# A change to a kernel

A Trainium2 kernel in raw Bass. Each change is traced through the code before it is run; then its result is given, and at the end why.

## The inputs

From the reference program:

~~~python
D_MODEL = 1024
BATCH = 1
SEQ = 256
DEPTH = 2
EPS = 1e-6
BLOCK_Q = 128
D_FF = 2816
GLA_HEADS = 4
GLA_DK = 64
GLA_DV = 128
GLA_GATE_RANK = 16
GLA_GATE_NORMALIZER = 16.0
GLA_CHUNK = 64
FOX_HEADS = 8
FOX_DH = 64
DSA_HEADS = 16
DSA_DH = 64
DSA_LATENT = 256
IDX_HEADS = 8
IDX_DIM = 64
TOPK_MAX = 256
T5_BUCKETS = 32
T5_MAX_DIST = 128
N_EVEN = (DEPTH + 1) // 2
N_ODD = DEPTH // 2
EVEN_SIZES = (GLA_HEADS * GLA_DK, GLA_HEADS * GLA_DK, GLA_HEADS * GLA_DV, GLA_HEADS * GLA_DV, GLA_GATE_RANK,
              FOX_HEADS * FOX_DH, FOX_HEADS * FOX_DH, FOX_HEADS * FOX_DH, FOX_HEADS)
ODD_SIZES = (DSA_HEADS * DSA_DH, DSA_LATENT, IDX_HEADS * IDX_DIM, IDX_DIM, IDX_HEADS)
D_IN_EVEN = sum(EVEN_SIZES)
D_IN_ODD = sum(ODD_SIZES)
EVEN_SPLITS = tuple(int(v) for v in np.cumsum(EVEN_SIZES)[:-1])
ODD_SPLITS = tuple(int(v) for v in np.cumsum(ODD_SIZES)[:-1])
D_MIX_EVEN = GLA_HEADS * GLA_DV + FOX_HEADS * FOX_DH
D_MIX_ODD = DSA_HEADS * DSA_DH
N_HEADS = 8
def setup_inputs(seed=0):
    out = dict(first_inputs(seed))
    for name, value in second_inputs(seed + 1).items():
        if name != "x":
            out[name + "_2"] = value
    return out
def setup_inputs(seed=0):
    import zlib
    import numpy as np
    out = dict(_drawn_inputs(seed))
    spreads = {}
    factors = {'gla_b_gate': 5.069,
     'gla_norm_g': 3.243,
     'mla_kv_norm_g': 8.0,
     'final_norm_g': 2.691,
     'conv_dw_b_2': 7.91,
     'conv_ln_g_2': 26.032,
     'conv_ln_b_2': 24.769}
    for name, (base, spread) in spreads.items():
        noise = np.random.default_rng([zlib.crc32(name.encode()), seed]).standard_normal(out[name].shape)
        drawn = base * np.exp(spread * noise) if base else spread * noise
        out[name] = __import__('jax').numpy.asarray(drawn.astype(out[name].dtype))
    for name, factor in factors.items():
        out[name] = (out[name] * factor).astype(out[name].dtype)
    return out
~~~

## The kernel

This version passes the check below. Parts that the changes do not touch are left out, as marked.

~~~python
import math
from contextlib import ExitStack
import numpy as np
import concourse.bass as bass
from concourse import mybir
ALU = mybir.AluOpType
ACT = mybir.ActivationFunctionType
AX = mybir.AxisListType
F32 = mybir.dt.float32
F32R = mybir.dt.float32r
I32 = mybir.dt.int32
U32 = mybir.dt.uint32
P = 128
T = 256
TB = T // P
D = 1024
KT = D // P
FF = 2816
FF_STEPS = FF // 256
# ... lines 20 to 34 left out
ROT = HD // 4
# ... lines 36 to 41 left out
ADA_PER_FFN = 12
V_NORM, V_FINAL, V_GLA, V_MLA, V_MIXG, V_MIXB, V_FFNG, V_FFNB = 0, 48, 56, 57, 59, 75, 91, 107
V_DWB, V_CLNG, V_CLNB, V_C, V_ADA = 0, 8, 16, 24, 32
# ... lines 45 to 49 left out
def constants():
# ... lines 51 to 55 left out
    half = ROT // 2
    freq = np.zeros((P, 1), np.float32)
    turn = np.zeros((P, P), np.float32)
# ... lines 59 to 64 left out
class Signal:
    def __init__(self, sem):
        self.sem, self.first, self.times, self.total = sem, {}, {}, 0
    def plan(self, stage, times):
        self.first[stage], self.times[stage] = self.total, times
        self.total += times
    def at(self, stage, n=None):
        return self.first[stage] + (self.times[stage] if n is None else n)
def shifted(value, turn, per_turn):
    return value if turn is None else turn * per_turn + value
def build(nc, A, out, upto=None):
# ... lines 76 to 78 left out
    def signal(name):
        return Signal(ctx.enter_context(nc.semaphore(name)))
# ... lines 81 to 90 left out
    base, n_chunks = {}, 0
    for kind, s in STAGES:
        base[s] = n_chunks
# ... lines 94 to 99 left out
    xh = sb("xh", [P, KT, T], F32R)
    xl = sb("xl", [P, KT, T], F32R)
    hh = sb("hh", [P, 3, 512], F32R)
    hl = sb("hl", [P, 3, 512], F32R)
    root = sb("root", [P, T])
    rstd = sb("rstd", [P, T])
    ident = sb("ident", [P, P])
    ones = sb("ones", [P, P])
    vecT = sb("vecT", [P, 4, P])
# ... lines 109 to 120 left out
    csil = sb("csil", [P, KT])
    arena = sb("arena", [P, ARENA])
    class Carver:
        def __init__(self, at=0):
            self.at = at
        def take(self, size, pattern=None, **sizes):
            v = arena[:, self.at:self.at + size]
            self.at += size
            assert self.at <= ARENA, self.at
            return v.rearrange(pattern, **sizes) if pattern else v
    c = Carver()
# ... lines 132 to 137 stand in the diff
    pj = c.take(12 * 512, "p (n t) -> p n t", n=12)
    glow = c.take(T)
    at_z = c.at
    zs, za, gk = c.take(2 * T), c.take(2 * T), c.take(2 * T)
    fz, fa, fsum = c.take(T), c.take(T), c.take(T)
    gs = c.take(2 * T, "p (m t) -> p m t", m=2)
    at_e = c.at
    eg, eng = c.take(2 * T), c.take(2 * T)
# ... lines 146 to 156 left out
    osq, oroot, orstd = Carver(at_z).take(4 * T), Carver(at_e).take(4 * T), Carver(at_k).take(4 * T)
    c = Carver(ARENA - ATT)
# ... lines 159 to 161 left out
    c = Carver(7 * 512)
# ... lines 163 to 189 left out
    cosT, sinT, turn = c.take(T), c.take(T), c.take(P)
# ... lines 191 to 193 left out
    c = Carver(9 * 1024)
# ... lines 195 to 197 left out
    c = Carver(9 * 1024)
# ... lines 199 to 201 left out
    bank = [ctx.enter_context(nc.psum_tensor(f"bank{i}", [P, 512], F32)) for i in range(8)]
# ... lines 203 to 207 left out
    chunk_used = signal("chunk_used")
# ... lines 209 to 213 left out
    vec_made = signal("vec_made")
    x_ready = signal("x_ready")
    sq_made = signal("sq_made")
    stat_made = signal("stat_made")
    root_made = signal("root_made")
    rstd_made = signal("rstd_made")
    xn_made = signal("xn_made")
    xh_made = signal("xh_made")
# ... lines 222 to 227 stand in the diff
    hl_made = signal("hl_made")
    proj_out = signal("proj_out")
    wsm_loaded = signal("wsm_loaded")
    small_made = signal("small_made")
    gla_pe = signal("gla_pe")
    gla_act = signal("gla_act")
    gla_dve = signal("gla_dve")
    bias_stored = signal("bias_stored")
# ... lines 236 to 252 left out
    csil_made = signal("csil_made")
# ... lines 254 to 265 left out
    cln_pe = signal("cln_pe")
    cln_act = signal("cln_act")
    cln_dve = signal("cln_dve")
    merged = signal("merged")
    y_out = signal("y_out")
    cen_made = signal("cen_made")
    ln_made = signal("ln_made")
    out_made = signal("out_made")
# ... lines 274 to 279 stand in the diff
        x_of[s] = xstage
        if kind == "rms":
# ... lines 282 to 288 stand in the diff
                x_ready.plan(s, KT)
                xstage = s
        if kind == "even":
            proj_out.plan(s, 12)
            xh_made.plan(s, 1 + 4)
            xl_made.plan(s, 1 + 4)
            x_ready.plan(s, 4)
            xstage = s
            heads_of[s] = 8
        if kind == "odd":
            proj_out.plan(s, 7)
            xh_made.plan(s, 8)
            xl_made.plan(s, 8)
            x_ready.plan(s, 4)
            xstage = s
            heads_of[s] = 16
        if kind == "mod":
            for g in (xn_made, xh_made, xl_made):
                g.plan(s, KT)
        if kind == "mix":
            heads_of[s] = 8
            proj_out.plan(s, 18)
            glu_made.plan(s, 1)
            conv_made.plan(s, CONV_K * 2)
            for g, n in ((rope_pe, 4), (rope_dve, 4), (ao_made, 4), (cln_pe, 2), (cln_act, 3 + CT), (cln_dve, 1 + CT),
                         (xh_made, 1 + CT + 4), (xl_made, 1 + CT + 4), (merged, 4), (y_out, 4), (x_ready, 4)):
                g.plan(s, n)
            xstage = s
        if kind == "ln":
            for g, n in ((stat_made, 2), (root_made, 2), (cen_made, 4), (sq_made, 4), (rstd_made, 1), (ln_made, KT), (x_ready, KT)):
                g.plan(s, n)
            xstage = s
        if kind == "sq":
            y_out.plan(s, 4)
        if s in heads_of:
            for g in (score_made, ns_made, p_made, pn_made, pt_made, pt_out, pv_made):
                g.plan(s, heads_of[s])
        if kind in ("ffn", "sq"):
            steps = FF_STEPS if kind == "ffn" else FF2_STEPS
# ... lines 328 to 333 stand in the diff
            xstage = s
    def xr(stage, k):
        src = x_of[stage]
        return x_ready.at(src, k + 1 if x_ready.times[src] == KT else k // 2 + 1)
    XL_FIRST = {"even": 1, "odd": 0}
    X_TILE = {"even": 4, "odd": 0, "mix0": 0, "mix1": 0}
    def flat(v):
        return v.rearrange("p k t -> p (k t)")
    def vec(tile, row):
        return vecT[:, tile, row:row + 1]
# ... lines 344 to 366 left out
    def half(h):
# ... lines 368 to 394 left out
    def acc_ready(eng, s, q):
        if q < 3:
            eng.wait_ge(acc_made.sem, acc_made.at(s, q + 1))
        else:
            eng.wait_ge(chunk_used.sem, base[s] + CHUNKS_OF[KIND[s]])
# ... lines 400 to 402 left out
    ADA_OF = {f"ffn{i}": divmod(i * ADA_PER_FFN, 24) for i in range(4)}
# ... lines 404 to 409 left out
    def _(sp):
# ... lines 411 to 435 left out
        def load(c, src, view, turn=None, per_turn=0):
            if c >= RING:
                sp.wait_ge(lo_made.sem, shifted(c - RING + 1, turn, per_turn))
# ... lines 439 to 443 left out
        def sp_ffn(s):
            n_in, steps, body, _ = ffn_shape(s)
# ... lines 446 to 452 left out
            def step(i, st, turn):
                c = c0 + (0 if st == 0 else n_in + (n_in + 1) * (st - 1))
                per = (n_in + 1) * body
# ... lines 456 to 465 left out
            def with_ada(i, st, turn):
# ... lines 467 to 471 left out
                if s in ADA_OF and st == 1:
                    if s != "ffn0":
                        sp.wait_ge(x_ready.sem, x_ready.at(x_of[s]))
# ... lines 475 to 490 left out
        def sp_odd_small():
            sp.wait_ge(x_ready.sem, x_ready.at("even"))
# ... lines 493 to 497 left out
        def sp_odd(s):
            for n, col in enumerate(ODD_COLS):
# ... lines 500 to 506 left out
                if n == 5:
                    sp.wait_ge(ada_made.sem, ada_made.at("ffn2"))
# ... lines 509 to 540 left out
    def _(pool):
# ... lines 542 to 561 left out
        for at in (0, 256):
# ... lines 563 to 581 left out
        def pool_ada(s):
            first, c0 = n_step[0], ada_summed.at(s, 0)
            per_chunk = 3
            pool.wait_ge(csil_made.sem, 1)
            if s != "ffn0":
                pool.wait_ge(ada_turned.sem, int(s[3:]))
            with pool.Fori(0, ADA_PER_FFN // 2) as g:
                for slot in range(2):
# ... lines 590 to 594 left out
                    pool.tensor_tensor(tiles, tiles, csil[:, :].unsqueeze(2).broadcast_to((P, KT, T)), ALU.mult).then_inc(pool_step.sem, 1)
# ... lines 596 to 618 left out
        def pool_mix(s):
# ... lines 620 to 624 left out
            with pool.Fori(0, (CONV_K - 1) // 2) as g:
                for b in range(2):
                    w = vecT[:, 2 + l, bass.ds(g * (2 * CT) + ((1 + b) * CT + 2), 2)].unsqueeze(2).broadcast_to((P, 2, T))
                    pool.tensor_tensor(ptmp[:, b, :, :], hpad[:, 2:4, bass.ds(g * 2 + (1 + b), T)], w, ALU.mult).then_inc(pool_step.sem, 1)
# ... lines 629 to 642 left out
    def _(pe):
# ... lines 644 to 666 left out
        def pe_table():
            pe.wait_ge(const_made.sem, N_CONST)
            pe.wait_ge(table_loaded.sem, 16 * 2)
            pe.wait_ge(root_made.sem, 1)
            pe.matmul(bank[STAT][0:16, 0:BIAS_COLS], bt[0:32, 0:16], bt[0:32, 16:16 + BIAS_COLS], start=True,
                      stop=True).then_inc(setup_pe.sem, 1)
        def pe_rms(s):
            for k in range(KT):
                pe.wait_ge(sq_made.sem, sq_made.at(s, k + 1))
                last = pe.matmul(bank[STAT][:, 0:T], ones[:, :], xn[:, k, :], start=(k == 0), stop=(k == KT - 1))
            last.then_inc(stat_made.sem, 1)
        def pe_ffn(s, moving):
            n_in, steps, body, bufs = ffn_shape(s)
            c0 = base[s]
            def down(c, i, st, turn):
                pe.wait_ge(lo_made.sem, shifted(c + 1, turn, (n_in + 1) * body))
                pe.wait_ge(hl_made.sem, shifted(hl_made.at(s, n_in * (st + 1)), turn, n_in * body))
                final = st == steps - 1
                for k, m in [(k, m) for m in range(KT) for k in range(2)] if final else [(k, m) for k in range(2) for m in range(KT)]:
# ... lines 686 to 688 left out
                    last = three(o, a, b, hh[:, st % bufs, mv], hl[:, st % bufs, mv],
                                 start=(st == 0 and k == 0 and m % 2 == 0),
                                 stop=(final and k == 1), skip_group_check=True)
                    if final and k == 1 and m % 2 == 1 and m < KT - 1:
                        last.then_inc(acc_made.sem, 1)
                last.then_inc(chunk_used.sem, 1)
            def up_sq(c, st, turn, per):
                o = bank[4 + st % 3]
                pe.wait_ge(lo_made.sem, shifted(c + 1, turn, per))
                if st >= 2:
                    pe.wait_ge(act_made.sem, shifted(act_made.at(s, st - 2), turn, body))
                for f, k in [(f, k) for f in range(2) for k in range(KT)] if st > 0 else [(f, k) for k in range(KT) for f in range(2)]:
                    if st == 0 and f == 0:
                        pe.wait_ge(xl_made.sem, xl_made.at(moving, k + 1))
                    last = three(o[:, f * T:(f + 1) * T], *tile_of(c, k, f, T), xh[:, k, :], xl[:, k, :],
                                 start=(k == 0 and f == 0) if st == 0 else (k == 0), stop=(k == KT - 1), skip_group_check=True)
                last.then_inc(chunk_used.sem, 1)
            def step(i, st, turn):
                c = c0 + (0 if st == 0 else n_in + (n_in + 1) * (st - 1))
                per = (n_in + 1) * body
                if n_in == 1:
                    up_sq(c, st, turn, per)
                    if st > 0:
# ... lines 712 to 718 stand in the diff
                    for f, k in tiles:
                        if st == 0 and half == 0 and f == 0:
                            pe.wait_ge(xl_made.sem, xl_made.at(moving, k + 1))
                        last = three(bank[4 + f][:, half * T:(half + 1) * T], *tile_of(c + half, k, f, T),
                                     xh[:, k, :], xl[:, k, :], start=(k == 0), stop=(k == KT - 1))
# ... lines 724 to 732 stand in the diff
            pe.wait_ge(lo_made.sem, c + 1)
            for k in range(KT):
                pe.wait_ge(xl_made.sem, xl_made.at(moving, k + 1))
                for m in range(2):
                    last = three(bank[2][:, m * T:(m + 1) * T], *tile_of(c, k, m, T), xh[:, k, :], xl[:, k, :],
                                 start=(k == 0 and m == 0), stop=(k == KT - 1), skip_group_check=True)
            last.then_inc(chunk_used.sem, 1)
        def pe_chunk(s, n, c, tokens_out):
# ... lines 741 to 743 left out
            for m in range(2):
                for k in range(KT):
                    o = bank[2 + n % 2][:, m * T:(m + 1) * T]
                    if tokens_out:
                        tok = slice(m * P, (m + 1) * P)
                        col = slice(k * T, (k + 1) * T)
                        last = three(o, xh[:, k, tok], xl[:, k, tok], wh[:, c % RING, col], wl[:, c % RING, col],
                                     start=(k == 0), stop=(k == KT - 1))
                    else:
                        last = three(o, *tile_of(c, k, m, T), xh[:, k, :], xl[:, k, :], start=(k == 0), stop=(k == KT - 1))
            last.then_inc(chunk_used.sem, 1)
        def ready(s, k):
            return {"mix": 1 + CT + 1 + k // 2, "even": 1 + max(0, k - 3), "odd": k + 1}[KIND[s]]
        def pe_out(s, c0):
# ... lines 758 to 760 left out
            for ks in (range(0, 4), range(4, KT)):
                for j in range(2):
                    for m in range(2):
                        for k in ks:
                            pe.wait_ge(xl_made.sem, xl_made.at(s, ready(s, k)))
                            last = three(bank[2 + j][:, m * T:(m + 1) * T], *tile_of(c0 + j, k, m, T), xh[:, k, :], xl[:, k, :],
                                         start=(k == 0 and m == 0), stop=(k == KT - 1), skip_group_check=True)
                    if ks[0] > 0:
                        last.then_inc(chunk_used.sem, 1)
            for j in range(2, 4):
                c = c0 + j
                pe.wait_ge(lo_made.sem, c + 1)
                if j >= 2:
                    if KIND[s] == "mix":
                        pe.wait_ge(y_out.sem, y_out.at(s, j - 1))
                    else:
                        pe.wait_ge(x_ready.sem, x_ready.at(s, j - 1))
# ... lines 778 to 781 left out
                last.then_inc(chunk_used.sem, 1)
        def pe_attention(s, meanwhile=None):
# ... lines 784 to 803 left out
            def output(h):
                pe.wait_ge(pt_out.sem, pt_out.at(s, h + 1))
                pair = h // 2
                if pair >= 2 and h % 2 == 0:
                    if KIND[s] == "mix":
                        pe.wait_ge(ao_made.sem, ao_made.at(s, pair - 1))
                    else:
                        pe.wait_ge(xl_made.sem, xl_made.at(s, XL_FIRST[s] + pair - 1))
                b = bank[pair % 2]
                pe.matmul(b[half(h), 0:T], v(h, 0), pt[:, h % 2, 0:T], start=True, stop=False)
                pe.matmul(b[half(h), P:T], v(h, 1), pt[:, h % 2, T:384], start=False, stop=True).then_inc(pv_made.sem, 1)
# ... lines 815 to 823 left out
        def pe_even(s, moving):
            c0 = base[s]
            def small():
                pe.wait_ge(wsm_loaded.sem, 16 * 5)
                for k in range(KT):
                    pe.wait_ge(xn_made.sem, xn_made.at(moving, k + 1))
                    last = pe.matmul(bank[STAT][0:40, 0:T], wsm[:, k, 0:40], xn[:, k, :], start=(k == 0), stop=(k == KT - 1))
                last.then_inc(small_made.sem, 1)
            def z():
                pe.wait_ge(gla_act.sem, G_ACT["glow"])
                pe.wait_ge(ada_made.sem, ada_made.at("ffn0"))
# ... lines 835 to 901 left out
        def pe_odd(s, moving):
# ... lines 903 to 910 left out
            def small():
                pe.wait_ge(wsm_loaded.sem, 16 * 8)
                for o, cols in ((bank[6][:, 0:T], slice(0, P)), (bank[6][0:8, T:2 * T], slice(P, P + 8))):
                    for k in range(KT):
                        pe.wait_ge(xn_made.sem, xn_made.at(moving, k + 1))
                        last = pe.matmul(o, wsm[:, k, cols], xn[:, k, :], start=(k == 0), stop=(k == KT - 1))
                last.then_inc(mla_pe.sem, 1)
            def cnorm():
                pe.wait_ge(mla_act.sem, M_ACT["csq"])
                pe.wait_ge(ada_made.sem, ada_made.at("ffn2"))
# ... lines 921 to 965 left out
        def pe_ada(s):
            pe.wait_ge(ada_summed.sem, ada_summed.at(s))
            for n in range(2 * ADA_PER_FFN):
                last = pe.matmul(bank[7][:, n:n + 1], ada_sum[:, n // 2, (n % 2) * P:(n % 2 + 1) * P], ones[:, 0:1], start=True, stop=True)
            last.then_inc(ada_turned.sem, 1)
        def pe_mix(s, moving):
# ... lines 972 to 1000 left out
            for n in range(4):
# ... lines 1002 to 1008 left out
                pe.wait_ge(xl_made.sem, xl_made.at(s, 1 if n < 2 else 1 + CT))
                for m in range(4):
                    for k in range(4):
                        at = slice(k * 512 + m * P, k * 512 + (m + 1) * P)
                        kk = 4 * (n // 2) + k
                        last = three(bank[first + m // 2][:, (m % 2) * T:(m % 2 + 1) * T], wh[:, c % RING, at], wl[:, c % RING, at],
                                     xh[:, kk, :], xl[:, kk, :], start=(k == 0), stop=(k == 3))
                last.then_inc(chunk_used.sem, 1)
            pe_out(s, c0 + 22)
        def pe_ln(s):
            for k in range(KT):
                pe.wait_ge(x_ready.sem, xr(s, k))
# ... lines 1021 to 1026 left out
        def pe_store():
            for q in range(2):
                for k in range(4 * q, 4 * q + 4):
                    pe.wait_ge(x_ready.sem, x_ready.at(xstage, k + 1))
                    for b in range(TB):
                        last = pe.transpose(bank[2 * q + b][:, (k % 4) * P:(k % 4 + 1) * P], x[:, k, b * P:(b + 1) * P], ident[:, :])
                last.then_inc(out_made.sem, 1)
        pe_setup()
# ... lines 1035 to 1045 stand in the diff
            if kind == "even":
                pe_even(s, moving)
            if kind == "odd":
                pe_odd(s, moving)
            if kind == "mod":
                moving = s
            if kind == "mix":
                pe_mix(s, moving)
# ... lines 1054 to 1057 left out
    def _(act):
        def hi(c, turn=None, per_turn=0):
            if turn is None and c >= n_chunks:
                return
            act.wait_ge(loaded[c % RING].sem, shifted(16 * (c // RING + 1), turn, 16 * per_turn // RING))
            if c >= RING:
                act.wait_ge(chunk_used.sem, shifted(c - RING + 1, turn, per_turn))
            act.activation(wh[:, c % RING, :], raw[:, c % RING, :], ACT.Copy).then_inc(hi_made.sem, 1)
        def act_setup():
            for q in range(4):
# ... lines 1068 to 1090 stand in the diff
                act.activation(xh[:, k, :], xn[:, k, :], ACT.Copy).then_inc(xh_made.sem, 1)
            hi(base[s] + 2)
        def act_ffn(s):
            n_in, steps, body, bufs = ffn_shape(s)
            func = ACT.Silu if KIND[s] == "ffn" else ACT.Relu
            c0 = base[s]
            def step(i, st, turn):
                c = c0 + (0 if st == 0 else n_in + (n_in + 1) * (st - 1))
                per = (n_in + 1) * body
                if n_in == 1:
                    act.wait_ge(chunk_used.sem, shifted(c + 1, turn, per))
                    act.activation(flat(fs), bank[4 + st % 3][:, :], func).then_inc(act_made.sem, 1)
                    hi(c + RING, turn, per)
                    act.wait_ge(h_made.sem, shifted(h_made.at(s, st + 1), turn, body))
                    act.activation(hh[:, st % bufs, :], flat(fh[:, st % bufs, :, :]), ACT.Copy).then_inc(hh_made.sem, 1)
                    if st > 0:
                        hi(c + 1 + RING, turn, per)
                    if st == 1:
# ... lines 1109 to 1124 stand in the diff
                    acc_ready(act, s, q)
                    if q >= 2:
                        act.wait_ge(x_ready.sem, x_ready.at(s, q - 1))
                    for m in range(2):
                        last = act.activation(yt[:, q % 2, m * T:(m + 1) * T], bank[q][:, m * T:(m + 1) * T], ACT.Identity,
                                              scale=ada(int(s[2:]), 5, 2 * q + m, 1))
                    last.then_inc(y_out.sem, 1)
        n_step = [1]
# ... lines 1133 to 1136 left out
        def act_chunk(s, n, c, func=ACT.Copy, pj=pj):
            act.wait_ge(chunk_used.sem, c + 1)
            act.activation(pj[:, n, :], bank[2 + n % 2][:, :], func).then_inc(proj_out.sem, 1)
            hi(c + RING)
        def act_attention(s, meanwhile=None):
            H = heads_of[s]
            def exps(h):
# ... lines 1144 to 1146 left out
                act.activation(pr[:, h % 3, 0:P], ns[:, h % 2, 0:P], ACT.Exp, bias=nm[:, h % 2, 0:1], scale=-1.0,
                               accum_out=rs[:, h % 2, 0:1])
                act.activation(pr[:, h % 3, P:384], ns[:, h % 2, P:384], ACT.Exp, bias=nm[:, h % 2, 1:2], scale=-1.0,
# ... lines 1150 to 1153 left out
            def upper(pair):
# ... lines 1155 to 1158 left out
                act.activation(xh[:, X_TILE[s] + pair, :], bank[pair % 2][:, 0:T], ACT.Copy).then_inc(xh_made.sem, 1)
# ... lines 1160 to 1168 left out
        def act_even(s):
# ... lines 1170 to 1204 left out
            def norm():
                act.wait_ge(gla_pe.sem, G_PE["ostat"])
                act.activation(oroot[:, 0:512], bank[4][:, :], ACT.Sqrt, scale=1.0 / DV, bias=epsc[:, 0:1])
                act.activation(oroot[:, 512:1024], bank[5][:, :], ACT.Sqrt, scale=1.0 / DV, bias=epsc[:, 0:1]).then_inc(gla_act.sem, 1)
            def halves():
                act.wait_ge(chunk_used.sem, c0 + 12)
                act.wait_ge(gla_dve.sem, G_DVE["o"])
                act.activation(xh[:, 0:4, :].rearrange("p (a b) t -> p a b t", b=2), osq.rearrange("p (b a t) -> p a b t", a=2, b=2),
                               ACT.Copy).then_inc(xh_made.sem, 1)
# ... lines 1214 to 1222 left out
        def act_odd(s):
# ... lines 1224 to 1235 left out
            def cnorm():
                act.wait_ge(mla_pe.sem, M_PE["cstat"])
                act.activation(root[:, :], bank[7][:, 0:T], ACT.Sqrt, scale=1.0 / LAT, bias=epsc[:, 0:1]).then_inc(mla_act.sem, 1)
            def index():
                act.wait_ge(mla_pe.sem, M_PE["widx"])
                act.activation(wixT.rearrange("p b h -> p (b h)"), bank[6][:, 0:16], ACT.Copy, scale=8 ** -0.5).then_inc(mla_act.sem, 1)
                for h in range(8):
# ... lines 1243 to 1245 left out
                    act.activation(rl[:, h % 2, :], bank[QUAD[h % 4]][:, 0:384], ACT.Relu, scale=SCALE).then_inc(mla_act.sem, 1)
# ... lines 1247 to 1267 left out
        def act_mod(s, before):
            i = MODS.index(s)
            act.wait_ge(fold_made.sem, i // 2 + 1)
            for k in range(KT):
                act.wait_ge(xn_made.sem, xn_made.at(s, k + 1))
                act.activation(xh[:, k, :], xn[:, k, :], ACT.Identity, bias=fold[:, i, 1, k:k + 1]).then_inc(xh_made.sem, 1)
            hi(base[s] + 2)
        def act_ln_bias(s):
# ... lines 1276 to 1278 left out
            for k in range(KT):
                act.wait_ge(ln_made.sem, ln_made.at(s, k + 1))
                act.activation(x[:, k, :], x[:, k, :], ACT.Identity, bias=vec(0, b + KT * l + k)).then_inc(x_ready.sem, 1)
        def act_mix(s):
# ... lines 1283 to 1290 left out
            act.activation(flat(xh[:, 0:4, :]), flat(ao), ACT.Copy).then_inc(xh_made.sem, 1)
            act.wait_ge(cln_pe.sem, cln_pe.at(s, 1))
            act.activation(cmu, bank[6][:, 0:T], ACT.Copy, scale=1.0 / CW).then_inc(cln_act.sem, 1)
# ... lines 1294 to 1297 left out
            act.activation(root[:, :], bank[7][:, 0:T], ACT.Sqrt, scale=1.0 / CW, bias=epsc[:, 1:2]).then_inc(cln_act.sem, 1)
            for ct in range(CT):
                act.wait_ge(cln_dve.sem, cln_dve.at(s, 2 + ct))
                act.activation(ctmp[:, ct, :], cacc[:, ct, :], ACT.Silu, bias=vec(1, V_CLNB + 4 * l + ct)).then_inc(cln_act.sem, 1)
                act.wait_ge(cln_act.sem, cln_act.at(s, 4 + ct))
                act.activation(xh[:, 4 + ct, :], ctmp[:, ct, :], ACT.Copy).then_inc(xh_made.sem, 1)
            hi(c0 + 19 + RING)
            for i in range(4):
                if i == 2:
                    hi(c0 + 20 + RING)
                act.wait_ge(merged.sem, merged.at(s, i + 1))
                act.activation(flat(xh[:, 2 * i:2 * i + 2, :]), flat(xn[:, 2 * i:2 * i + 2, :]), ACT.Copy).then_inc(xh_made.sem, 1)
            hi(c0 + 21 + RING)
            act.wait_ge(ada_made.sem, 4)
            act_scaled(s, c0 + 22, l, 2)
        def act_scaled(s, c0, l, part):
            for j in range(4):
                act.wait_ge(chunk_used.sem, c0 + j + 1)
                if j >= 2:
                    act.wait_ge(x_ready.sem, x_ready.at(s, j - 1))
                for m in range(2):
                    last = act.activation(yt[:, j % 2, m * T:(m + 1) * T], bank[2 + j % 2][:, m * T:(m + 1) * T], ACT.Identity,
                                          scale=ada(l, part, 2 * j + m, 1))
                last.then_inc(y_out.sem, 1)
                if j < 3:
                    hi(c0 + j + RING)
        def act_ln(s):
            act.wait_ge(stat_made.sem, stat_made.at(s, 1))
            act.activation(rstd[:, :], bank[6][:, 0:T], ACT.Copy, scale=1.0 / D).then_inc(root_made.sem, 1)
            for q in range(4):
                act.wait_ge(cen_made.sem, cen_made.at(s, q + 1))
                act.activation(xn[:, 2 * q:2 * q + 2, :], x[:, 2 * q:2 * q + 2, :], ACT.Square).then_inc(sq_made.sem, 1)
            act.wait_ge(stat_made.sem, stat_made.at(s, 2))
            act.activation(root[:, :], bank[7][:, 0:T], ACT.Sqrt, scale=1.0 / D, bias=epsc[:, 1:2]).then_inc(root_made.sem, 1)
            if s == STAGES[-1][1]:
                act_ln_bias(s)
        def act_store():
            for q in range(2):
# ... lines 1336 to 1346 stand in the diff
                act_even(s)
            if kind == "odd":
                act_odd(s)
            if kind == "ada":
                act_rope()
            if kind == "mod":
                act_mod(s, x_of[s])
            if kind == "mix":
# ... lines 1355 to 1359 left out
    def _(dve):
        def lo(c, turn=None, per_turn=0):
            if turn is None and c >= n_chunks:
                return
            dve.wait_ge(hi_made.sem, shifted(c + 1, turn, per_turn))
            dve.tensor_tensor(wl[:, c % RING, :], raw[:, c % RING, :], wh[:, c % RING, :].bitcast(F32), ALU.subtract).then_inc(lo_made.sem, 1)
        def dve_setup():
            dve.wait_ge(setup_pe.sem, 5)
            for v in range(4):
                last = dve.tensor_copy(vecT[:, v, 0:V_ROWS[v]], bank[7][:, v * P:v * P + V_ROWS[v]])
            last.then_inc(vec_made.sem, 1)
            dve.wait_ge(vec_made.sem, 1)
        def xrest(s, k):
# ... lines 1373 to 1378 stand in the diff
                return
            dve.wait_ge(rstd_made.sem, rstd_made.at(s))
            for k in range(KT):
                scaled(xn, V_NORM + int(s[3:]) * KT, k).then_inc(xn_made.sem, 1)
                if k >= 1:
                    xrest(s, k - 1)
            xrest(s, KT - 1)
            lo(base[s] + 2)
        def scaled(dst, gain, k):
            return dve.scalar_tensor_tensor(out=dst[:, k, :], in0=x[:, k, :], scalar=vec(0, gain + k), in1=rstd[:, :],
                                            op0=ALU.mult, op1=ALU.mult)
        def dve_ffn(s):
            n_in, steps, body, bufs = ffn_shape(s)
            c0 = base[s]
            def step(i, st, turn):
                c = c0 + (0 if st == 0 else n_in + (n_in + 1) * (st - 1))
                per = (n_in + 1) * body
                if n_in == 1:
                    dve.wait_ge(act_made.sem, shifted(act_made.at(s, st + 1), turn, body))
                    h = flat(fh[:, st % bufs, :, :])
                    dve.tensor_tensor(h, flat(fs), flat(fs), ALU.mult).then_inc(h_made.sem, 1)
                    lo(c + RING, turn, per)
                    dve.wait_ge(hh_made.sem, shifted(hh_made.at(s, st + 1), turn, body))
                    dve.tensor_tensor(hl[:, st % bufs, :], h, hh[:, st % bufs, :].bitcast(F32), ALU.subtract).then_inc(hl_made.sem, 1)
                    if st > 0:
                        lo(c + 1 + RING, turn, per)
                    if st == 1:
                        dve_ln_gain(x_of[s])
# ... lines 1407 to 1414 stand in the diff
                    mv = slice(f * T, (f + 1) * T)
                    dve.tensor_tensor(hl[:, st % bufs, mv], fh[:, st % bufs, f, :], hh[:, st % bufs, mv].bitcast(F32),
# ... lines 1417 to 1422 stand in the diff
                xs = x[:, 2 * q:2 * q + 2, :].rearrange("p k t -> p (k t)")
                if KIND[s] == "ffn":
                    dve.scalar_tensor_tensor(out=xs, in0=bank[q][:, :], scalar=0.5, in1=xs, op0=ALU.mult,
                                             op1=ALU.add).then_inc(x_ready.sem, 1)
                else:
                    dve.wait_ge(y_out.sem, y_out.at(s, q + 1))
                    dve.wait_ge(x_ready.sem, x_ready.at(x_of[s]))
                    dve.scalar_tensor_tensor(out=xs, in0=xs, scalar=ALPHA, in1=yt[:, q % 2, :], op0=ALU.mult,
                                             op1=ALU.add).then_inc(x_ready.sem, 1)
# ... lines 1432 to 1436 left out
        def dve_attention(s, meanwhile=None):
            H = heads_of[s]
            mask = att_of(s)[3]
            def masked(h):
                dve.wait_ge(score_made.sem, score_made.at(s, h + 1))
                if s == "odd":
# ... lines 1443 to 1447 left out
            def normalise(h):
                dve.wait_ge(p_made.sem, p_made.at(s, h + 1))
                link(dve.reciprocal(ri[:, h % 2, :], rs[:, h % 2, :]))
                for b, at in enumerate((slice(0, P), slice(P, 384))):
                    last = dve.tensor_scalar(pr[:, h % 3, at], pr[:, h % 3, at], ri[:, h % 2, b:b + 1], None, ALU.mult)
                last.then_inc(pn_made.sem, 1)
            def rest(pair):
# ... lines 1455 to 1457 left out
                dve.wait_ge(xh_made.sem, xh_made.at(s, i + 1))
                t = X_TILE[s] + pair
                dve.tensor_tensor(xl[:, t, :], bank[pair % 2][:, 0:T], xh[:, t, :].bitcast(F32), ALU.subtract).then_inc(xl_made.sem, 1)
# ... lines 1461 to 1469 left out
        def dve_out(s, c0):
            for j in range(4):
                dve.wait_ge(chunk_used.sem, c0 + j + 1)
                xs = x[:, 2 * j:2 * j + 2, :].rearrange("p k t -> p (k t)")
                dve.tensor_tensor(xs, bank[2 + j % 2][:, :], xs, ALU.add).then_inc(x_ready.sem, 1)
                if j < 3:
                    lo(c0 + j + RING)
        def dve_even(s):
# ... lines 1478 to 1481 left out
            def z():
                dve.wait_ge(gla_dve.sem, G_DVE["fz"])
                dve.wait_ge(gla_act.sem, G_ACT["z"])
                dve.scalar_tensor_tensor(out=za, in0=zs, scalar=-1.0, in1=zs, op0=ALU.mult, op1=ALU.max).then_inc(gla_dve.sem, 1)
                dve.scalar_tensor_tensor(out=fa[32:40, :], in0=fz[32:40, :], scalar=-1.0, in1=fz[32:40, :], op0=ALU.mult,
                                         op1=ALU.max).then_inc(gla_dve.sem, 1)
            def log_sigmoid():
                dve.wait_ge(gla_act.sem, G_ACT["lnf"])
                dve.scalar_tensor_tensor(out=gk, in0=zs, scalar=0.0, in1=za, op0=ALU.min, op1=ALU.subtract).then_inc(gla_dve.sem, 1)
                link(dve.scalar_tensor_tensor(out=fz[32:40, :], in0=fz[32:40, :], scalar=0.0, in1=fa[32:40, :], op0=ALU.min,
                                              op1=ALU.subtract))
                dve.tensor_tensor_scan(fsum[32:40, :], onesT[32:40, :], fz[32:40, :], 0.0, ALU.mult, ALU.add).then_inc(gla_dve.sem, 1)
            def decayed():
# ... lines 1495 to 1499 left out
                dve.tensor_tensor(flat(ke), pj[:, E_K, :], flat(eke), ALU.mult).then_inc(gla_dve.sem, 1)
# ... lines 1501 to 1520 left out
            def norm():
# ... lines 1522 to 1529 left out
                dve.tensor_tensor(o4, o4, pj[:, E_G:E_G + 2, :].rearrange("p a (b t) -> p a b t", b=2), ALU.mult).then_inc(gla_dve.sem, 1)
            def halves():
                o4 = osq.rearrange("p (b a t) -> p a b t", a=2, b=2)
                dve.wait_ge(xh_made.sem, xh_made.at(s, 1))
                dve.tensor_tensor(xl[:, 0:4, :].rearrange("p (a b) t -> p a b t", b=2), o4,
                                  xh[:, 0:4, :].rearrange("p (a b) t -> p a b t", b=2).bitcast(F32), ALU.subtract).then_inc(xl_made.sem, 1)
# ... lines 1536 to 1587 left out
        def dve_ada(s):
            (l, first), n = ADA_OF[s], 2 * ADA_PER_FFN
            at = slice(2 * first, 2 * first + n)
            dve.wait_ge(ada_turned.sem, ada_made.at(s))
            link(dve.tensor_tensor(adaT[:, l, 0, at], bank[7][:, 0:n], vecT[:, 1, V_ADA + 48 * l + 2 * first:V_ADA + 48 * l + 2 * first + n], ALU.add))
            dve.tensor_scalar(adaT[:, l, 1, at], adaT[:, l, 0, at], 1.0, None, ALU.add).then_inc(ada_made.sem, 1)
# ... lines 1594 to 1606 left out
        def dve_mod(s, before):
            i = MODS.index(s)
            dve.wait_ge(fold_made.sem, i // 2 + 1)
            dve.wait_ge(rstd_made.sem, rstd_made.at(before))
            def rest(k):
                dve.wait_ge(xh_made.sem, xh_made.at(s, k + 1))
                dve.scalar_tensor_tensor(out=xl[:, k, :], in0=xn[:, k, :], scalar=fold[:, i, 1, k:k + 1], in1=xh[:, k, :].bitcast(F32),
                                         op0=ALU.add, op1=ALU.subtract).then_inc(xl_made.sem, 1)
            for k in range(KT):
                dve.scalar_tensor_tensor(out=xn[:, k, :], in0=x[:, k, :], scalar=fold[:, i, 0, k:k + 1], in1=rstd[:, :],
                                         op0=ALU.mult, op1=ALU.mult).then_inc(xn_made.sem, 1)
# ... lines 1618 to 1621 left out
        def dve_ln_gain(s):
            if s == "final":
                for k in range(KT):
                    scaled(x, V_FINAL, k).then_inc(x_ready.sem, 1)
# ... lines 1626 to 1629 left out
        def dve_mix(s):
            l, c0 = int(s[3:]), base[s]
            taps = [(j, ct) for j in range(CONV_K) for ct in range(2)]
            def convolve(count):
                for j, ct in taps[:count]:
                    n = j * 2 + ct
                    w, src = vec(2 + l, j * CT + ct), hpad[:, ct, j:j + T]
                    if j == 0:
                        dve.wait_ge(glu_made.sem, glu_made.at(s))
                        dve.tensor_scalar(cacc[:, ct, :], src, w, vec(1, V_DWB + 4 * l + ct), ALU.mult, ALU.add).then_inc(conv_made.sem, 1)
# ... lines 1640 to 1644 left out
            def gated():
                dve.wait_ge(proj_out.sem, proj_out.at(s, 4))
                tiles = lambda n: pm[:, n:n + 2, :].rearrange("p n (j t) -> p (n j) t", j=2)
                dve.tensor_tensor(hpad[:, :, CONV_K - 1:], tiles(0), tiles(2), ALU.mult).then_inc(glu_made.sem, 1)
# ... lines 1649 to 1674 left out
            dve.wait_ge(xh_made.sem, xh_made.at(s, 1))
            dve.tensor_tensor(flat(xl[:, 0:4, :]), flat(ao), flat(xh[:, 0:4, :]).bitcast(F32), ALU.subtract).then_inc(xl_made.sem, 1)
            dve.wait_ge(cln_act.sem, cln_act.at(s, 1))
            dve.tensor_tensor(cacc, cacc, cmu.unsqueeze(1).broadcast_to((P, CT, T)), ALU.subtract).then_inc(cln_dve.sem, 1)
            def gate_attention(n):
                dve.wait_ge(chunk_used.sem, c0 + 18 + n + 1)
# ... lines 1681 to 1684 left out
            def merge(n):
                dve.wait_ge(chunk_used.sem, c0 + 20 + n + 1)
# ... lines 1687 to 1691 left out
                for i in (2 * n, 2 * n + 1):
                    dve.wait_ge(xh_made.sem, xh_made.at(s, 1 + CT + i + 1))
                    at = slice(2 * i, 2 * i + 2)
                    dve.tensor_tensor(flat(xl[:, at, :]), flat(xn[:, at, :]), flat(xh[:, at, :]).bitcast(F32), ALU.subtract).then_inc(xl_made.sem, 1)
            link(gate_attention(0))
            dve.wait_ge(cln_act.sem, cln_act.at(s, 3))
            link(dve.reciprocal(rstd[:, :], root[:, :]))
            for ct in range(CT):
                dve.scalar_tensor_tensor(out=cacc[:, ct, :], in0=cacc[:, ct, :], scalar=vec(1, V_CLNG + 4 * l + ct), in1=rstd[:, :],
                                         op0=ALU.mult, op1=ALU.mult).then_inc(cln_dve.sem, 1)
            for ct in range(CT):
                dve.wait_ge(xh_made.sem, xh_made.at(s, 2 + ct))
                dve.tensor_tensor(xl[:, 4 + ct, :], ctmp[:, ct, :], xh[:, 4 + ct, :].bitcast(F32), ALU.subtract).then_inc(xl_made.sem, 1)
            lo(c0 + 18 + RING)
            link(gate_attention(1))
            lo(c0 + 19 + RING)
            merge(0)
            lo(c0 + 20 + RING)
            merge(1)
            lo(c0 + 21 + RING)
            dve.wait_ge(x_ready.sem, x_ready.at(x_of[s]))
            for j in range(4):
                dve.wait_ge(y_out.sem, y_out.at(s, j + 1))
                xs = flat(x[:, 2 * j:2 * j + 2, :])
                dve.scalar_tensor_tensor(out=xs, in0=xs, scalar=ALPHA, in1=yt[:, j % 2, :], op0=ALU.mult, op1=ALU.add).then_inc(x_ready.sem, 1)
                if j < 3:
                    lo(c0 + 22 + j + RING)
        def dve_ln(s):
            dve.wait_ge(root_made.sem, root_made.at(s, 1))
            for q in range(4):
                xs = x[:, 2 * q:2 * q + 2, :]
                last = dve.tensor_tensor(xs, xs, rstd[:, :].unsqueeze(1).broadcast_to((P, 2, T)), ALU.subtract).then_inc(cen_made.sem, 1)
            dve.wait_ge(root_made.sem, root_made.at(s, 2))
            dve.reciprocal(rstd[:, :], root[:, :]).then_inc(rstd_made.sem, 1)
            if s == STAGES[-1][1]:
                dve.wait_ge(rstd_made.sem, rstd_made.at(s))
# ... lines 1728 to 1738 stand in the diff
            if kind in ("ffn", "sq"):
                dve_ffn(s)
            if kind == "even":
                dve_even(s)
            if kind == "odd":
                dve_odd(s)
            if kind == "ada":
                dve.wait_ge(rope_made.sem, 4)
                dve.memset(hpad[:, :, 0:CONV_K - 1], 0.0)
            if kind == "mod":
                dve_mod(s, x_of[s])
                if s == "mod0a":
                    dve_ada("ffn3")
# ... lines 1752 to 1776 left out
~~~

## The check

Each version is built for the chip and then run in the instruction-level simulator with its race detector on. The run must end, and the outputs must be finite and agree with the reference within bounds. A version can fail by a data race, a semaphore race, a deadlock, NaN or inf, wrong values, a read of memory that it has not written, or a refusal by the build. The simulator fills memory that was never written with NaN and refuses most reads of bytes that still belong to an earlier tile.

## Change 1, to the kernel above

~~~diff
--- before.py
+++ after.py
@@ -132,6 +132,7 @@
     fs = c.take(512, "p (f t) -> p f t", f=2)
     fh = c.take(3 * 512, "p (b f t) -> p b f t", b=3, f=2)
     ada_raw = c.take(2 * CHUNK, "p (b n) -> p b n", b=2)
+    fab = [Carver(at).take(512, "p (h t) -> p h t", h=2) for at in (0, 3 * 512)]
     at_sum = c.at
     ada_sum = c.take(ADA_PER_FFN * T, "p (n t) -> p n t", n=ADA_PER_FFN)
     c = Carver()
@@ -222,6 +223,7 @@
     xl_made = signal("xl_made")
     a_made = signal("a_made")
     acc_made = signal("acc_made")
+    scaled_made = signal("scaled_made")
     act_made = signal("act_made")
     h_made = signal("h_made")
     hh_made = signal("hh_made")
@@ -274,6 +276,7 @@
     out_copied = signal("out_copied")
     out_copied_dve = signal("out_copied_dve")
     stored = signal("stored")
+    LATE_SCALE = ["rms0", "rms2", "rms3", "rms5"]
     x_ready.plan("in", 4)
     x_of, xstage, heads_of = {}, "in", {}
     for kind, s in STAGES:
@@ -282,7 +285,8 @@
             for g, n in ((sq_made, KT), (stat_made, 1), (root_made, 1), (rstd_made, 1)):
                 g.plan(s, n)
             if s != "final":
-                xn_made.plan(s, KT)
+                if s not in LATE_SCALE:
+                    xn_made.plan(s, KT)
                 xh_made.plan(s, KT)
                 xl_made.plan(s, KT)
             else:
@@ -328,6 +332,7 @@
             acc_made.plan(s, 3)
             if kind == "ffn":
                 a_made.plan(s, steps)
+                scaled_made.plan(s, 2 * steps)
             for g in (act_made, h_made, hh_made, hl_made):
                 g.plan(s, (2 if kind == "ffn" else 1) * steps)
             x_ready.plan(s, 4)
@@ -712,7 +717,7 @@
                         down(c + n_in, i, st - 1, turn)
                     return
                 if st > 0:
-                    pe.wait_ge(h_made.sem, shifted(h_made.at(s, 2 * st), turn, 2 * body))
+                    pe.wait_ge(scaled_made.sem, shifted(scaled_made.at(s, 2 * st), turn, 2 * body))
                 for half in range(n_in):
                     pe.wait_ge(lo_made.sem, shifted(c + half + 1, turn, per))
                     tiles = [(f, k) for f in range(2) for k in range(KT)] if st > 0 or half > 0 else [(f, k) for k in range(KT) for f in range(2)]
@@ -724,9 +729,15 @@
                         if f == 0 and k == KT - 1 and half == n_in - 1:
                             last.then_inc(a_made.sem, 1)
                     last.then_inc(chunk_used.sem, 1)
+                    if st == 0 and half == 0:
+                        pe_rms(moving)
                 if st == 0:
                     return
                 down(c + n_in, i, st - 1, turn)
+                if s == "ffn0" and st == 1:
+                    pe_table()
+                if s == "ffn2" and st == 1:
+                    pe_ada("ffn1")
             steps_of(pe, steps, 2, body, step)
             down(c0 + (n_in + 1) * steps - 1, None, steps - 1, None)
         def pe_first_chunk(s, c, moving):
@@ -1035,11 +1046,10 @@
         moving = None
         for (_, before), (kind, s) in zip([(None, None)] + STAGES, STAGES):
             if kind == "rms":
-                pe_rms(s)
-                if s == "rms0":
-                    pe_table()
-                if before in ADA_OF:
-                    pe_ada(before)
+                if s not in LATE_SCALE:
+                    pe_rms(s)
+                    if before in ADA_OF:
+                        pe_ada(before)
                 moving = s
             if kind in ("ffn", "sq"):
                 pe_ffn(s, moving)
@@ -1068,23 +1078,30 @@
                 act.wait_ge(setup_pe.sem, q + 1)
                 act.activation(x[:, 2 * q:2 * q + 2, :].rearrange("p k t -> p (k t)"), bank[q][:, :], ACT.Copy).then_inc(x_ready.sem, 1)
         def act_table():
-            act.wait_ge(vec_made.sem, 1)
-            act.activation(csil[:, :], vecT[:, 1, V_C:V_C + KT], ACT.Silu).then_inc(csil_made.sem, 1)
             rows8 = bt[0:16, 16 + BIAS_COLS:16 + 2 * BIAS_COLS]
             act.wait_ge(setup_pe.sem, 6)
             act.activation(rows8, bank[STAT][0:16, 0:BIAS_COLS], ACT.Copy, scale=8.0).then_inc(act_step.sem, 1)
             act.wait_ge(act_step.sem, 1)
             act.dma_start(bias_rows.ap(), rows8).then_inc(bias_stored.sem, 16)
         def act_rms(s):
+            if s in LATE_SCALE:
+                if s == "rms0":
+                    act.wait_ge(vec_made.sem, 1)
+                for k in range(KT):
+                    act.wait_ge(x_ready.sem, xr(s, k))
+                    act.activation(xh[:, k, :], x[:, k, :], ACT.Identity, scale=vec(0, V_NORM + int(s[3:]) * KT + k)).then_inc(xh_made.sem, 1)
+                if s == "rms0":
+                    hi(1)
             for k in range(KT):
                 act.wait_ge(x_ready.sem, xr(s, k))
                 act.activation(xn[:, k, :], x[:, k, :], ACT.Square).then_inc(sq_made.sem, 1)
             if s == "rms0":
-                hi(0)
-                hi(1)
+                act.activation(csil[:, :], vecT[:, 1, V_C:V_C + KT], ACT.Silu).then_inc(csil_made.sem, 1)
+            if s in LATE_SCALE:
+                hi(base[s] + 2)
             act.wait_ge(stat_made.sem, stat_made.at(s))
             act.activation(root[:, :], bank[STAT][:, 0:T], ACT.Sqrt, scale=1.0 / D, bias=epsc[:, 0:1]).then_inc(root_made.sem, 1)
-            if s == "final":
+            if s == "final" or s in LATE_SCALE:
                 return
             for k in range(KT):
                 act.wait_ge(xn_made.sem, xn_made.at(s, k + 1))
@@ -1109,16 +1126,17 @@
                         act_ln_bias(x_of[s])
                     return
                 hi(c + RING, turn, per)
-                act.wait_ge(a_made.sem, shifted(a_made.at(s, st + 1), turn, body))
-                act.activation(fs[:, 0, :], bank[4][:, 0:T], func).then_inc(act_made.sem, 1)
-                act.wait_ge(chunk_used.sem, shifted(c + n_in, turn, per))
-                act.activation(fs[:, 1, :], bank[5][:, 0:T], func).then_inc(act_made.sem, 1)
+                for f in range(2):
+                    act.wait_ge(scaled_made.sem, shifted(scaled_made.at(s, 2 * st + f + 1), turn, 2 * body))
+                    act.activation(fab[f][:, 0, :], fab[f][:, 0, :], func).then_inc(act_made.sem, 1)
                 hi(c + n_in - 1 + RING, turn, per)
                 for f in range(2):
                     act.wait_ge(h_made.sem, shifted(h_made.at(s, 2 * st + f + 1), turn, 2 * body))
                     act.activation(hh[:, st % bufs, f * T:(f + 1) * T], fh[:, st % bufs, f, :], ACT.Copy).then_inc(hh_made.sem, 1)
                 if st > 0:
                     hi(c + n_in + RING, turn, per)
+                if s == "ffn0" and st == 1:
+                    act_table()
             steps_of(act, steps, 2, body, step)
             if KIND[s] == "sq":
                 for q in range(4):
@@ -1336,11 +1354,10 @@
                 act.wait_ge(out_made.sem, q + 1)
                 act.activation(xin[:, 0, q * 512:(q + 1) * 512], bank[2 * q][:, :], ACT.Copy).then_inc(out_copied.sem, 1)
         act_setup()
+        hi(0)
         for kind, s in STAGES:
             if kind == "rms":
                 act_rms(s)
-                if s == "rms0":
-                    act_table()
             if kind in ("ffn", "sq"):
                 act_ffn(s)
             if kind == "even":
@@ -1373,6 +1390,18 @@
             dve.wait_ge(xh_made.sem, xh_made.at(s, k + 1))
             dve.tensor_tensor(xl[:, k, :], xn[:, k, :], xh[:, k, :].bitcast(F32), ALU.subtract).then_inc(xl_made.sem, 1)
         def dve_rms(s):
+            if s in LATE_SCALE:
+                for k in range(KT):
+                    dve.wait_ge(xh_made.sem, xh_made.at(s, k + 1))
+                    dve.scalar_tensor_tensor(out=xl[:, k, :], in0=x[:, k, :], scalar=vec(0, V_NORM + int(s[3:]) * KT + k),
+                                             in1=xh[:, k, :].bitcast(F32), op0=ALU.mult, op1=ALU.subtract).then_inc(xl_made.sem, 1)
+                if s == "rms0":
+                    lo(1)
+                lo(base[s] + 2)
+                dve.wait_ge(root_made.sem, root_made.at(s))
+                dve.reciprocal(rstd[:, :], root[:, :]).then_inc(rstd_made.sem, 1)
+                dve.wait_ge(rstd_made.sem, rstd_made.at(s))
+                return
             dve.wait_ge(root_made.sem, root_made.at(s))
             dve.reciprocal(rstd[:, :], root[:, :]).then_inc(rstd_made.sem, 1)
             if s == "final":
@@ -1407,8 +1436,16 @@
                     return
                 lo(c + RING, turn, per)
                 for f in range(2):
+                    if f == 0:
+                        dve.wait_ge(a_made.sem, shifted(a_made.at(s, st + 1), turn, body))
+                    else:
+                        dve.wait_ge(chunk_used.sem, shifted(c + n_in, turn, per))
+                    if st > 0:
+                        dve.wait_ge(h_made.sem, shifted(h_made.at(s, 2 * st), turn, 2 * body))
+                    dve.tensor_tensor(fab[f], bank[4 + f][:, :].rearrange("p (h t) -> p h t", h=2),
+                                      rstd[:, :].unsqueeze(1).broadcast_to((P, 2, T)), ALU.mult).then_inc(scaled_made.sem, 1)
                     dve.wait_ge(act_made.sem, shifted(act_made.at(s, 2 * st + f + 1), turn, 2 * body))
-                    dve.tensor_tensor(fh[:, st % bufs, f, :], fs[:, f, :], bank[4 + f][:, T:2 * T], ALU.mult).then_inc(h_made.sem, 1)
+                    dve.tensor_tensor(fh[:, st % bufs, f, :], fab[f][:, 0, :], fab[f][:, 1, :], ALU.mult).then_inc(h_made.sem, 1)
                 lo(c + n_in - 1 + RING, turn, per)
                 for f in range(2):
                     dve.wait_ge(hh_made.sem, shifted(hh_made.at(s, 2 * st + f + 1), turn, 2 * body))
@@ -1417,6 +1454,8 @@
                                       ALU.subtract).then_inc(hl_made.sem, 1)
                 if st > 0:
                     lo(c + n_in + RING, turn, per)
+                if s == "ffn2" and st == 1:
+                    dve_ada("ffn1")
             steps_of(dve, steps, 2, body, step)
             for q in range(4):
                 acc_ready(dve, s, q)
@@ -1728,11 +1767,10 @@
                 dve_ln_gain(s)
         dve_setup()
         lo(0)
-        lo(1)
         for (_, before), (kind, s) in zip([(None, None)] + STAGES, STAGES):
             if kind == "rms":
                 dve_rms(s)
-                if before in ADA_OF and s != "final":
+                if before in ADA_OF and s != "final" and s not in LATE_SCALE:
                     dve_ada(before)
                 if s == "rms5":
                     dve_fold(0)
~~~

### Trace

1. The hunks in order.
 - `fab`: two [P,2,256] fp32 views of the arena at columns 0–511 and 1536–2047.
 - `scaled_made`: new semaphore, planned `2 * steps` per "ffn" stage.
 - `LATE_SCALE`: rms0, rms2, rms3, rms5 lose `xn_made`.
 - PE: `step` waits on `scaled_made` instead of `h_made`; `pe_rms(moving)` moves inside step 0 after the first half; `pe_table` and `pe_ada("ffn1")` move to `st == 1`.
 - ACT: `act_rms` writes `xh` from `x` with gain only; `csil` moves; `act_table` moves into ffn0; `hi(0)` moves after setup; SiLU works in place on `fab[f][:, 0, :]`.
 - DVE: `dve_rms` writes `xl` from `x`; new multiply by `rstd` into `fab`; `dve_ada("ffn1")` moves; `lo(1)` moves.

2. Mathematics. RMS scale `rstd` is per token (free dim T) and the gain per partition, so W·(g·x)·rstd equals W·(g·x·rstd). Both halves, columns 0–255 and 256–511 of bank 4+f, are multiplied by `rstd` before SiLU and product. This agrees with the old values.

3. Arena space of `fab`. The carver starts at 0; lines 132–137 appear in the diff: `fs` takes 512, `fh` takes 1536, then `ada_raw`. The first hunk's context shows `fs`, `fh`, `ada_raw`. If `fs` starts at 0, then `fab[0]` covers `fs`, and 1536–2047 is the third `fh` buffer (512+1024). Does FFN use `fh` buffer 2? `st % bufs`, with `bufs` from hidden `ffn_shape`; `steps_of(..., 2, body)` and "3" buffers are for squares with `body` probably 3. For ffn, `fh[:, st % bufs]` with `bufs=2` leaves buffer 2 free. The literal `3 * 512` fits precisely that free slot. The return value's `bufs` is left out. If it were 3, at st=2 f=0 the `fh` write lands on columns 1536–1791, and f=1 scaling then overwrites it after `h_made` 2·st only. The chosen offset implies 2, but the line is not printed.

4. `c = Carver()` next restarts at 0, with `pj` and others over the same arena. `fs` was already used in FFN at the same columns, and `fh[2]` in squares, so stage hand-overs concern the same region. Who last touches columns 0–2047 before ffn2? Attention tenants at 0 precede through `x_ready`, which rms2 consumes. ffn0 begins after setup. Carver at `9*1024`, `7*512` start above 2048. The first `fab` write at ffn2 waits `a_made`, after PE has consumed `xl`, after `x_ready`, whose DVE add follows `y_out`; `pj`'s earlier readers feed those. It closes.

5. End of FFN to next stage. The last `fab` reads are DVE products, and ACT's in-place SiLU precedes them by `act_made`. Next stage writes of `pj` on ACT wait for `chunk_used` of later chunks, which follow `down` and so `hl_made`. Ordered.

6. Step 0, f=0. DVE waits `a_made` at 1, when bank 4 is complete in both halves. For st=0, half 0 order is (k,f), `start=(k==0)` for f=0 and f=1 in banks 4 and 5; half 1 order is f outer. `a_made` fires at f=0,k=7,half=1. DVE reads bank 4 while PE writes bank 5: distinct banks. f=1 waits `chunk_used` c+2. PE for st=1 waits `scaled_made` at 2·1=2 before rewriting banks 4 and 5. The reads are done by then.

7. `fab[f]` reuse at st=1: DVE waits `h_made` at 2·st=2, meaning both products of st=0 finished, so their reads are done. For f=1 same wait holds. ACT's reads finished before `act_made`. In the turn form, `scaled_made.at(s,2*st)` shifts by `2*body`; plan is 2·steps=22. Consistent with `h_made`.

8. ACT in-place: waits `scaled_made` 2st+f+1, then increments `act_made`; DVE waits the same number. DVE cycle: scale f0, wait act, product, scale f1. ACT f0, f1, then `hi(c+1+RING)`. Deadlock question: ACT runs `hi(c + RING)` before SiLU, needing chunk c used; same as before. DVE runs `lo(c + RING)` after that `hi`. No cycle. `fs[:, 0]` is no longer used by ffn.

9. Statistics. `pe_rms(moving)` after st=0, half 0 waits `sq_made`, reads `xn`, writes bank[STAT]. ACT squares come after all `xh`, before `hi(base+2)`, no dependency on PE. STAT might be 6 or 7; the FFN uses banks 4, 5 and 0–3, so either is free. PE half 0 needs `lo(base)`; half 1 needs `lo(base+1)`. For rms0, `hi(0)` after setup, `hi(1)` after xh, `lo(0)` before and `lo(1)` after xl. DVE `lo(base+2)` needs ACT `hi(base+2)`, emitted after the squares and before stat. `hi(2)` with RING: if c >= RING it waits `chunk_used` c−RING+1. For rms2, base+2 needs an older chunk only if RING ≥ 3; RING=3 gives chunk base−1, and RING=2 would need chunk `base` finished, before `pe_rms`, which PE reaches after signalling it. Both progress. Then DVE waits `root_made`, reached after `stat_made`. PE half 1 needs `lo(base+1)`, already issued by the previous stage's j<3 pattern. No cycle.

10. Does anything overwrite `xn` or bank STAT? ffn0 step 1 adds `pe_table` after `down`, writing bank[STAT][0:16]; it waits `root_made` 1, so ACT has read the statistic. `const_made`, `table_loaded` are setup semaphores. `act_table` then waits `setup_pe` 6, after ACT's step 1: ACT at st=1 needs nothing of `pe_table`. PE emits the table after `down(.., st-1=0)`. Next use of STAT: rms1's `pe_rms`, at PE, must follow ACT's read of bank STAT; `sq_made` for rms1 comes from ACT after that copy, and `x_ready`. Good.

11. Is `st == 1` traced outside the turn loop? `with_ada` on SP uses `s in ADA_OF and st == 1`, and `st == 1: dve_ln_gain` uses the same pattern, so st 1 is a prologue step. If the loop body began at 1, the SP work would repeat too; it therefore is single.

12. `pe_ada("ffn1")` at ffn2 step 1: writes bank 7 and waits `ada_summed` of ffn1. Pool fills it during ffn1: `pool_ada("ffn1")` waits `ada_turned` ≥ 1 and `csil_made`. `ffn1`'s tiles in `ada_sum`: the arena region from `at_sum`. Previously turned at the rms2 start; now one chunk later. SP for ffn2's own ada chunks at st 1 and Pool's `ada_turned` ≥ 2 guard `ada_sum`. SP's `ada_raw` loads for ffn2 wait `x_ready`, plus slot rules on left-out lines, not `ada_turned`. Does SP order matter? Pool waits `ada_turned` 2 before its Fori, PE emits it after down(st=0) without needing Pool's ffn2 work. SP may stall at st=1 in ada loads on Pool slots: weight chunks needed by PE through step 1 and `down(0)` must have been issued before or alongside. SP stalls until Pool frees a slot, Pool waits `ada_turned`, PE reaches `pe_ada` after chunks c..c+2 of step 1. `with_ada`'s order is hidden, but name suggests step first; and two `ada_raw` slots load first without stall. RING prefetch also helps. Possible but undecided.

13. bank 7 collision: if STAT is 7, `pe_ada` in ffn2 writes bank 7 after `pe_rms("rms3")`; is ACT's root read ordered? PE at st=1 waited `scaled_made` 2, after `rstd`, after root. Good. DVE's `dve_ada("ffn1")` reads bank 7 after `ada_turned` at ffn1; value `ada_made.at("ffn1")`. Order of `ada_made`: ffn0, ffn1, ffn2, ffn3 in DVE order. ffn0's: rms1 follows ffn0 and is not late, so handled. ffn2's follows at rms4, also not late. ffn1 then before ffn2: kept. For rms3/rms5: `before` of rms3 and rms5 — rms5 follows a stage ahead of ffn3; the final handles ffn3 via `dve_ada("ffn3")` in mod0a, PE-side similarly hidden or `before` at final ("final" is not late so `pe_ada("ffn3")`?) . rms3 precedes an ffn or not? With four ffns, each between rms: rms0-ffn0, rms1-even, ffn1 after rms2, rms3-ffn2, rms4-odd, rms5-ffn3. Then ffn1 directly precedes rms3, consistent with the hook moving into ffn2. DVE `adaT` consumers of ffn1 come later.

14. That layout places `rms3` right after ffn1: `x_ready` per pairs (`xr`). ACT's early `xh` writes for rms3 happen as soon as `x_ready(q)` of ffn1 rises. Does PE still read `xh` of ffn1? ffn1 x_ready needs the final down, which follows all up matmuls in PE order; completions are in program order. Safe. `xl` similarly. `xn` squares: earlier readers are PE `pe_rms`, long done. `rstd` is rewritten by DVE after `act_made` waits that cover its earlier readers; the earlier ACT `root` write waits stat. DVE reads of `rstd` in ffn follow `wait rstd_made`.

15. At rms3, ACT's `x` reads against DVE's writes: x is rewritten at ffn2's end, via `acc_ready` after everything; DVE's own `xl` read of `x` is long past, and ACT `Square` precedes `sq_made`. `xn_made` users after the late stages: `pe_even`/`pe_odd` use rms1/rms4, both still planned. `vecT` on ACT at rms0 has its `vec_made` wait; Pool's `csil` and later stages are ordered.

16. `xh` write from F32 `x` to F32R with rounding, `xl = x*g - xh`: legal; both SBUF inputs start at partition 0. Bank+`rstd` has one PSUM input. `ident`/`csil` waits keep `csil_made`=1. The ffn0 `hi(0)` uses count order 0,1,2 on ACT; `hi_made` order matches DVE `lo` 0,1,2.

17. Weighing: the riskiest new access is `fab[1]` over `fh` buffer 2, closed by `bufs` being 2 for ffn, a left-out line, with in-place reuse closed by the `h_made` wait. The SP ada/PE loop in step 12 is the second. No printed line shows a failure, so a pass is forecast.

Verdict before the run: it passes the check (chance of passing: 73 in 100).

### Result

The version failed with a data race.

~~~text
RaceCondition: Single-core race (core 0)
WRITE(xh) without proper synchronization with prior op READ(xh) which is PE instruction #2502, but this WRITE is only synchronized with PE instructions through #2499.
Prior Instruction I-3233 :  PE Matmult out=[dt.float32@bank3_set:[[512, 128], [1, 256]]] in=[dt.float32r@xh_set:[[2048, 128], [1, 256]], dt.float32r@wl_set:[[6144, 128], [1, 128]]] start_tensor_calc=False stop_tensor_calc=False tile_size=(128, 128) tile_position=(0, 0) 
Current Instruction I-11557 : ACT Activation wait:S[x_ready]>=9 out=[dt.float32r@xh_set:[[2048, 128], [1, 256]]] in=[dt.float32@x_set:[[2048, 128], [1, 256]], 0, dt.float32@vecT_set+16:[[512, 128], [1, 1]], 0] func=ActivationFunctionType.Identity  update:S[xh_made]++1
~~~

## Trying a fix

ACT's write of `xh` tile 0 waits for `x_ready` 9. The plan gives "in" 1-4, likely ffn0 5-8 and "even" 9-12, so this is rms2 after the first pair of "even". The prior op is PE's read of the same tile with `wl` into bank 3, likely chunk j = 3 of `pe_out`; ACT's last `hi` likely orders it only through j = 2, the message's #2499. The old `xh` write waited for `xn_made`, behind `rstd`, the statistic and all squares, hence the last `x_ready`. The new Identity waits only `xr(s, k)`. The repair must order the first `xh` write after the last `pe_out` matmul. The full `x_ready` count does so, since `dve_out` waits `chunk_used` at j = 3. Placed once in `act_rms`, it covers every late stage, rms5 included, and `xl` through `xh_made`.

~~~diff
--- before.py
+++ after.py
@@ -1088,4 +1088,5 @@
                 if s == "rms0":
                     act.wait_ge(vec_made.sem, 1)
+                act.wait_ge(x_ready.sem, x_ready.at(x_of[s]))
                 for k in range(KT):
                     act.wait_ge(x_ready.sem, xr(s, k))
~~~

The last `x_ready` increment follows the last output chunk, so no earlier PE read of `xh` or `xl` stays open. ACT already waited for that count before its last square, and no chunk of the preceding stage needs ACT work issued after the new wait, so no cycle appears. No count or space changes. What remains is a fault further on: `fab` over left-out tenants of the arena, or the moved `pe_ada("ffn1")` with its hidden loads. Chance of passing: 77 in 100.

The patched version passed the check.

The run confirms the order: ACT's first `xh` write now waits for the source stage's full `x_ready` count, and no race remained; the patched version was not run on a chip. It cures the fault after "even" and "odd". At rms0, and likely at rms3 after ffn1, no earlier chunk endangers `xh`, so there it orders more than needed and gives up starting tile by tile. `xl` needs no separate wait.

## Why change 1 failed

A partial signal proves only the chunks counted before it. `dve_out` gives its first add after `chunk_used` reaches `c0 + 1`, and `pe_out` reads all of `xh` again for each of its last two chunks. The matmuls of those two stand in left-out lines. The message's bank 3 and tile 0 fit j = 3, since j = 1 reads tile 0 before the `chunk_used` increment of j = 0, and `vecT_set+16` is the first gain column of rms2.

Before the change the write also stood behind `stat_made`. PE issues `pe_rms` after `pe_out`, and the TensorE page of the Trainium skill says that matmuls complete in program order.

A chip could be harmed too: the Trainium skill's architecture page calls unsynchronised concurrent access to one memory a real hazard, and the last output chunk could multiply rms2's operand (not run).

The trace in hindsight. No step tested rms2's `xh` write against `pe_out`. Step 14 asked the right question, "Does PE still read `xh`", but only for rms3, where it closes: the final `down` reads `hh`, after all up matmuls. Step 4 said that arena hand-overs were ordered by "`x_ready`, whose DVE add follows `y_out`"; for even and odd the printed `dve_out` waits for `chunk_used` at `c0 + j + 1` instead. Step 4 also set rms2 before ffn2, while the layout in step 13 has rms2 feed ffn1. Step 12 made a like slip: `pe_ada("ffn1")` stood at the start of rms3, the stage after ffn1, not of rms2, and it moved behind steps 0 and 1 of ffn2, which is more than one chunk.

Setting that wait beside `act.wait_ge(x_ready.sem, xr(s, k))` and the loop `for j in range(2, 4)` in `pe_out` would have shown the gap. Step 1 listed the loss of `xn_made` without asking what else it ordered.

Step 9 left RING open; the row length 6144 of `wl` in the message over 2048 per chunk gives 3, so `hi(base[s] + 2)` waits for `chunk_used` at `base[s]`, but after the `xh` writes. What steps 3 and 12 suspected is kept in the patched version, which passed, so it was not this fault.

To carry over. When an operand buffer is filled earlier by dropping a statistic's chain of waits, check what that chain ordered: a partial result's signal, such as the first `x_ready` of an output projection, does not show that later chunks have stopped reading the old operand.
